# A change to a kernel

A Trainium2 kernel in raw Bass. Each change is traced through the code before it is run; then its result is given, and at the end why.

## The inputs

From the reference program:

~~~python
D_MODEL = 1024
BATCH = 1
SEQ = 1024
DEPTH = 1
CHUNK = 64
BLOCK = 128
N_META = 16
FRONT = BLOCK
META_START = FRONT - N_META
N_MIXERS = 3
SB_DIM = 128
SB_HEADS = D_MODEL // SB_DIM
DIFF_DIM = 128
DIFF_HEADS = D_MODEL // (2 * DIFF_DIM)
SWA_DIM = 64
SWA_Q_HEADS = D_MODEL // SWA_DIM
SWA_KV_HEADS = SWA_Q_HEADS // 8
SWA_GROUP = SWA_Q_HEADS // SWA_KV_HEADS
WINDOW = 128
WINDOW_CHUNKS = WINDOW // CHUNK
D_FF = 2816
ROPE_THETA = 10000.0
RMS_EPS = 1e-5
NEG = -1e30
HI = lax.Precision.HIGHEST
kernel_name = "hybrid_stickbreak_diff_swa_macaron"
_drawn_inputs = setup_inputs
def setup_inputs(seed: int = 0) -> dict:
    key = jax.random.key(seed)
    ks = jax.random.split(key, 19)
    n_sb = len(range(0, DEPTH, N_MIXERS))
    n_diff = len(range(1, DEPTH, N_MIXERS))
    n_swa = len(range(2, DEPTH, N_MIXERS))
    def normal(k, shape, scale):
        return scale * jax.random.normal(k, shape, jnp.float32)
    def gain(k, shape):
        return 1.0 + 0.02 * jax.random.normal(k, shape, jnp.float32)
    swa_cols = (SWA_Q_HEADS + 2 * SWA_KV_HEADS) * SWA_DIM
    return {
        "x": normal(ks[0], (BATCH, SEQ, D_MODEL), 1.0),
        "meta_tokens": normal(ks[1], (N_META, D_MODEL), 1.0),
        "ffn1_norm": gain(ks[2], (DEPTH, D_MODEL)),
        "ffn1_w_in": normal(ks[3], (DEPTH, D_MODEL, 2 * D_FF), D_MODEL ** -0.5),
        "ffn1_w_out": normal(ks[4], (DEPTH, D_FF, D_MODEL), D_FF ** -0.5),
        "mix_norm": gain(ks[5], (DEPTH, D_MODEL)),
        "ffn2_norm": gain(ks[6], (DEPTH, D_MODEL)),
        "ffn2_w_in": normal(ks[7], (DEPTH, D_MODEL, 2 * D_FF), D_MODEL ** -0.5),
        "ffn2_w_out": normal(ks[8], (DEPTH, D_FF, D_MODEL), D_FF ** -0.5),
        "sb_w_qkv": normal(ks[9], (n_sb, D_MODEL, 3 * SB_HEADS * SB_DIM), D_MODEL ** -0.5),
        "sb_w_o": normal(ks[10], (n_sb, SB_HEADS * SB_DIM, D_MODEL), D_MODEL ** -0.5),
        "diff_w_qkv": normal(ks[11], (n_diff, D_MODEL, 3 * DIFF_HEADS * 2 * DIFF_DIM), D_MODEL ** -0.5),
        "diff_lambda": normal(ks[12], (n_diff, 4, DIFF_DIM), 0.1),
        "diff_subln": gain(ks[13], (n_diff, 2 * DIFF_DIM)),
        "diff_w_o": normal(ks[14], (n_diff, DIFF_HEADS * 2 * DIFF_DIM, D_MODEL), D_MODEL ** -0.5),
        "swa_w_qkv": normal(ks[15], (n_swa, D_MODEL, swa_cols), D_MODEL ** -0.5),
        "swa_sinks": normal(ks[16], (n_swa, SWA_Q_HEADS), 0.5),
        "swa_w_o": normal(ks[17], (n_swa, SWA_Q_HEADS * SWA_DIM, D_MODEL), D_MODEL ** -0.5),
        "final_norm": gain(ks[18], (D_MODEL,)),
    }
def setup_inputs(seed=0):
    import zlib
    import numpy as np
    out = dict(_drawn_inputs(seed))
    spreads = {}
    factors = {'meta_tokens': 3.045,
     'ffn1_norm': 6.193,
     'mix_norm': 4.176,
     'ffn2_norm': 8.0,
     'final_norm': 2.901}
    for name, (base, spread) in spreads.items():
        noise = np.random.default_rng([zlib.crc32(name.encode()), seed]).standard_normal(out[name].shape)
        drawn = base * np.exp(spread * noise) if base else spread * noise
        out[name] = __import__('jax').numpy.asarray(drawn.astype(out[name].dtype))
    for name, factor in factors.items():
        out[name] = (out[name] * factor).astype(out[name].dtype)
    return out
~~~

## The kernel

This version passes the check below. Parts that the changes do not touch are left out, as marked.

~~~python
from contextlib import ExitStack
import concourse.bass as bass
from concourse import mybir
F32 = mybir.dt.float32
F32R = mybir.dt.float32r
ALU = mybir.AluOpType
ACT = mybir.ActivationFunctionType
P = 128
BANK = 512
FRAMES, META, D_MODEL = 1024, 16, 1024
TOKENS = FRAMES + META
KT = D_MODEL // P
D_FF = 2816
FF_PAIRS = D_FF // (2 * P)
FF_TILES = D_FF // P
HK = KT // 2
HEADS = 8
EPS = 1e-5
Q_SCALE = float(P) ** -0.5
NEG = -1e30
ALL_CHUNKS = [(0, 348), (348, 348), (696, 344)]
FRAME_CHUNKS = [(0, BANK), (BANK, BANK)]
HALF = (TOKENS // 2, FRAMES // 2)
UNIT_CHUNKS = (2, 1)
PRODUCTS = 7
LAST = PRODUCTS * (FF_TILES - 1)
TARGETS = "abcdadc"
SLOT_OF = (0, 1, 2, 3, 4, 5, 3)
UNIT_BANKS = ({"a": 0, "b": 6, "c": 2, "d": 4}, {"a": 0, "b": 1, "c": 2, "d": 5})
INPUT_OF = (0, 4, 1, 2, 5, 6, 3)
MADE = (1, 3, 5, 4, 6, 7, 8)
MAKES = 8
BY_DVE = (1, 3)
BUFFERS = 10
def input_los(m):
    by_dve = sum(i % PRODUCTS in BY_DVE for i in range(m))
    return by_dve, m - by_dve
META_TILE = FRAMES // P
X_TILES = [range(0, 5), range(5, META_TILE + 1)]
def attention_steps():
    steps = []
    for chunk in (1, 0):
        q_begin, q_end = chunk * BANK, (chunk + 1) * BANK
        for tile in range(q_end // P - 1, -1, -1):
            first = min(max(tile * P, q_begin), q_end - 2 * P)
            mask = None if tile * P < q_begin else P - (tile * P - first)
            steps.append((chunk, tile, first, q_end - first, mask))
        steps.append((chunk, META_TILE, q_begin, BANK, None))
    return steps
STEPS = attention_steps()
S = len(STEPS)
COMPLETIONS = sum(tile != META_TILE for _, tile, _, _, _ in STEPS)
LAST_OF_CHUNK = {chunk: max(t for t in range(S) if STEPS[t][0] == chunk) for chunk in (0, 1)}
SLOTS = S + 4
G_Q1, G_VT, G_K, G_O = 0, 1, 4, 7
K_ORDER = (2, 1, 0)
O_GROUPS, V_GROUPS = 16, 3
LAST_O_ORDER = [*range(KT, 2 * KT), *range(KT)]
LAST_O_BANKS = (6, 7, 0, 1)
LAST_O_SPLITS = (LAST_OF_CHUNK[1] + 2, S + 1)
LAST_O_AHEAD = 3
Q1_BANK, VT_BANKS, K_BANKS, V_BANKS = 7, (0, 1, 2), (6, 7, 3), (6, 7, 6)
FIRST_V_BANKS = (6, 7, 5)
Q0_BANK, O_BANK = 6, 7
VT_GROUPS = [(0, 4), (4, 8), (8, 9)]
V_FIRST_SLOT = KT + 1
V_SLOT = V_FIRST_SLOT + KT
OLD_GROUPS = V_GROUPS + G_O + V_GROUPS
GROUPS = G_O + O_GROUPS + V_GROUPS
def first_v_group(first):
    return G_O if first else G_O + O_GROUPS
def group_base(h):
    return V_GROUPS if isinstance(h, int) and h == 0 else GROUPS * h - (GROUPS - OLD_GROUPS)
GROUPS_BEFORE_LAST_O = GROUPS * HEADS - (GROUPS - OLD_GROUPS) - V_GROUPS
def completions_before(t):
    return sum(STEPS[s][1] != META_TILE for s in range(t))
def pool_splits(c, kt):
    return kt % 2 == 1
def wait(engine, semaphore, value):
    if isinstance(value, int) and value <= 0:
        return
    engine.wait_ge(semaphore, value)
def build(nc, x, meta, gains_in, w1_in, w1_out, w2_in, w2_out, w_qkv, w_o, g_final, out):
    ctx = ExitStack()
    with ctx:
        def sbuf(name, shape, dtype):
            return ctx.enter_context(nc.sbuf_tensor(name, shape, dtype))
        def sem(name):
            return ctx.enter_context(nc.semaphore(name))
        h = sbuf("h", [P, KT, TOKENS], F32)
        arena = sbuf("arena", [P, 35360], F32R)
        scratch = sbuf("scratch", [P, 8320], F32)
# ... lines 93 to 101 left out
        psum = ctx.enter_context(nc.psum_tensor("psum", [P, 8, BANK], F32))
        hidden_dram = nc.dram_tensor("hidden", (FF_TILES * P, TOKENS), F32).ap()
        def piece(arena, at, *dims):
            size = 1
            for n in dims:
                size *= n
            flat = arena[:, at:at + size]
            if len(dims) == 2:
                return flat.rearrange("p (a b) -> p a b", a=dims[0])
            if len(dims) == 3:
                return flat.rearrange("p (a b c) -> p a b c", a=dims[0], b=dims[1])
            if len(dims) == 4:
                return flat.rearrange("p (a b c d) -> p a b c d", a=dims[0], b=dims[1], c=dims[2])
            return flat
        def banks(n, at):
            if UNIT_CHUNKS[n] == 1:
                return psum[:, at, 0:HALF[n]]
            return psum[:, at:at + 2, 0:HALF[n] // 2]
        def flat(n, ap):
            return ap if UNIT_CHUNKS[n] == 1 else ap.rearrange("p (c w) -> p c w", c=UNIT_CHUNKS[n])
        def target(n, name):
            return banks(n, UNIT_BANKS[n][name])
        u_hi = piece(arena, 0, KT, TOKENS)
        u_lo = piece(arena, KT * TOKENS, KT, TOKENS)
        work = arena[:, 2 * KT * TOKENS:]
        x_tiles = piece(scratch, 0, 4, D_MODEL)
        sq_half = [piece(scratch, 4096, 3, HALF[n]) for n in range(2)]
        parts = [piece(scratch, 3072, BUFFERS, HALF[n]) for n in range(2)]
        sq = piece(scratch, 4096, 3, BANK)
        rstd = piece(scratch, 5632, 2, BANK)
        un = piece(scratch, 6656, 3, BANK)
        raw_gu = piece(scratch, 0, 2, KT, P)
        a11, a12 = raw_gu[:, 0, 0:HK], raw_gu[:, 0, HK:KT]
        a21, a22 = raw_gu[:, 1, 0:HK], raw_gu[:, 1, HK:KT]
        s3 = piece(scratch, 2048, HK, P)
        s2 = piece(scratch, 2560, HK, P)
        xy, c22, g0, g1, u0 = (scratch[:, 3072 + 520 * j:3072 + 520 * (j + 1)] for j in range(5))
        raw_d = piece(scratch, 0, 2, D_MODEL)
        raw_h = piece(scratch, 5672, 2, TOKENS)
        stage_a = piece(scratch, 0, 2, D_MODEL)
        zs = piece(scratch, 2048, 4, BANK)
        sp = piece(scratch, 4096, 3, BANK)
        wf = piece(scratch, 5632, 2, BANK)
# ... lines 145 to 149 left out
        def region(j):
            at = 6 * 1024 + (PRODUCTS - 1 - j) * 4160
            return arena[:, at:at + 4160]
        def inputs(n, j):
            return region(j)[:, 0:2 * HK * HALF[n]].rearrange("p (a k t) -> p a k t", a=2, k=HK)
# ... lines 155 to 167 left out
        w_lo = piece(work, 17696, 2, BANK)
# ... lines 169 to 214 left out
        CONSTANTS = 8
        NORM_BANKS = ((2, 4), (0, 1, 2), (3, 4))
        def ffn_over(engine, n):
            chunks = len(ALL_CHUNKS) if n == 0 else len(FRAME_CHUNKS)
            engine.wait_ge(ffns[n]["added"], FF_PAIRS * chunks * KT)
        def split_through(engine, m):
            by_pool = sum(pool_splits(i // KT, i % KT) for i in range(m + 1))
            wait(engine, norms[1]["lo"], m + 1 - by_pool)
            wait(engine, norms[1]["lo_pool"], by_pool)
        def norm_over(engine):
            split_through(engine, KT * len(ALL_CHUNKS) - 1)
        def inputs_made(engine, n, m):
            by_dve, by_pool = input_los(m)
            wait(engine, norms[2 * n]["lo"], by_dve)
            wait(engine, norms[2 * n]["lo_pool"], by_pool)
# ... lines 230 to 232 left out
            def load_x(t):
                rows = META if t == META_TILE else P
                src = meta[:, :] if t == META_TILE else x[t * P:(t + 1) * P, :]
                if t >= 4:
                    sp_eng.wait_ge(x_transposed, t - 3)
                sp_eng.dma_start(x_tiles[0:rows, t % 4, :], src).then_inc(x_loaded[t % 4], 16)
            def load_weights(n, u):
                s, w_in = ffns[n], (w1_in, w2_in)[n]
                gate = w_in[:, bass.ds(u * P, P)].rearrange("(k p) f -> p k f", p=P)
                up = w_in[:, bass.ds((u + FF_TILES) * P, P)].rearrange("(k p) f -> p k f", p=P)
                if not isinstance(u, int):
                    sp_eng.wait_ge(s["mixed"], 4 * u)
                sp_eng.dma_start(raw_gu[:, 0], gate).then_inc(s["w_loaded"], 16)
                if not isinstance(u, int):
                    sp_eng.wait_ge(s["w_lo"], PRODUCTS * u - 2)
                sp_eng.dma_start(raw_gu[:, 1], up).then_inc(s["w_loaded"], 16)
            def store_hidden(n, u):
                s, half = ffns[n], HALF[n]
                rows = hidden_dram[bass.ds(u * P, P), :]
                sp_eng.wait_ge(s["hid0"], u + 1)
                sp_eng.dma_start(rows[:, 0:half], u0[:, 0:half]).then_inc(s["hid_stored"], 16)
                sp_eng.wait_ge(s["hid1"], u + 1)
                sp_eng.dma_start(rows[:, half:2 * half], c22[:, 0:half]).then_inc(s["hid_stored"], 16)
            def load_down(n, i):
                s, w_out = ffns[n], (w1_out, w2_out)[n]
                down = w_out[bass.ds(i * (2 * P), 2 * P), :].rearrange("(t p) d -> p t d", p=P)
                sp_eng.dma_start(raw_d, down).then_inc(s["d_loaded"], 16)
            def load_hidden(n, i):
                s = ffns[n]
                rows = hidden_dram[bass.ds(i * (2 * P), 2 * P), 0:2 * HALF[n]].rearrange("(t p) d -> p t d", p=P)
                sp_eng.dma_start(raw_h[:, :, 0:2 * HALF[n]], rows).then_inc(s["h_loaded"], 16)
# ... lines 264 to 287 left out
            def load_a(unit, kind, head):
                slot = unit[0] % 2
                if kind == 3:
                    src = w_o[bass.ds(head * P, P), :]
                else:
                    src = w_qkv[:, bass.ds((head + kind * HEADS) * P, P)].rearrange("(k p) f -> p k f", p=P)
                dst = stage_a[:, slot, :]
                if kind != 3:
                    dst = dst.rearrange("p (k f) -> p k f", k=KT)
                wait(sp_eng, a_split, unit[0] - 1 + 4 * unit[1])
                sp_eng.dma_start(dst, src).then_inc(a_loaded[slot], 16)
# ... lines 299 to 319 left out
        def _(pool):
            nc.gpsimd.memset(ident[:], 0.0).then_inc(const_set, 1)
            nc.gpsimd.memset(ones[:], 1.0).then_inc(const_set, 1)
            nc.gpsimd.memset(h[:, 0, 0:3 * P], 0.0).then_inc(const_set, 1)
            pool.wait_ge(const_set, 3)
            nc.gpsimd.affine_select(out=ident[:], in_=ident[:], compare_op=ALU.not_equal, fill=1.0, base=0,
# ... lines 326 to 332 left out
            pool.wait_ge(const_set, 4)
            nc.gpsimd.tensor_copy(ident_r[:], ident[:]).then_inc(const_set, 1)
            def norm_lo(c):
                s, (at, cols) = norms[1], ALL_CHUNKS[c]
                for kt in range(KT):
                    if pool_splits(c, kt):
                        m = c * KT + kt
                        pool.wait_ge(s["hi"], m + 1)
                        nc.gpsimd.tensor_tensor(u_lo[:, kt, at:at + cols], un[:, m % 3, 0:cols],
                                                u_hi[:, kt, at:at + cols].bitcast(F32), ALU.subtract)\
                            .then_inc(s["lo_pool"], 1)
            def ffn(n):
                s, half = ffns[n], HALF[n]
                sources = (a11, s2, a21, s3, a12, a22, s2)
                def weight_lo(v, count):
                    slot = ring[:, SLOT_OF[v]]
                    pool.wait_ge(s["w_hi"], count)
                    nc.gpsimd.tensor_tensor(slot[:, 1], sources[v], slot[:, 0].bitcast(F32), ALU.subtract)\
                        .then_inc(s["w_lo"], 1)
                def mix(out, in0, in1, op):
                    nc.gpsimd.tensor_tensor(out, in0, in1, op).then_inc(s["mixed"], 1)
                def down_lo(i, j):
                    pool.wait_ge(s["d_hi"], i + 1)
                    nc.gpsimd.tensor_tensor(wd[j][:, 1], raw_d, wd[j][:, 0].bitcast(F32), ALU.subtract)\
                        .then_inc(s["d_lo"], 1)
                def hidden_lo(i, j):
                    pool.wait_ge(s["h_hi"], i + 1)
                    nc.gpsimd.tensor_tensor(hid[j][1][:, :, 0:2 * half], raw_h[:, :, 0:2 * half],
                                            hid[j][0][:, :, 0:2 * half].bitcast(F32), ALU.subtract)\
                        .then_inc(s["h_lo"], 1)
                if n == 1:
                    pool.wait_ge(w_done, S * HEADS)
                pool.wait_ge(s["w_loaded"], 32)
                mix(s3, a11, a21, ALU.subtract)
                pool.wait_ge(s["mixed"], 1)
                mix(a21, a21, a22, ALU.add)
                pool.wait_ge(s["mixed"], 2)
                mix(s2, a21, a11, ALU.subtract)
                weight_lo(0, 1)
                weight_lo(1, 2)
                weight_lo(2, 3)
                weight_lo(4, 4)
                pool.wait_ge(s["w_lo"], 4)
                mix(s2, a12, s2, ALU.subtract)
                weight_lo(5, 5)
                for p in range(HK):
                    for e in range(PRODUCTS):
                        if e in BY_DVE:
                            continue
                        m = PRODUCTS * p + e
                        v = inputs(n, INPUT_OF.index(e))
                        pool.wait_ge(norms[2 * n]["hi"], m + 1)
                        nc.gpsimd.tensor_tensor(v[:, 1, p], parts[n][:, m % BUFFERS], v[:, 0, p].bitcast(F32),
                                                ALU.subtract).then_inc(norms[2 * n]["lo_pool"], 1)
                with pool.Fori(0, FF_TILES - 1) as u:
                    for at, v in enumerate((3, 0, 6, 1, 2, 4, 5)):
                        weight_lo(v, PRODUCTS * u + 6 + at)
                weight_lo(3, LAST + 6)
                down_lo(0, 0)
                weight_lo(6, LAST + 7)
                hidden_lo(0, 0)
                with pool.Fori(0, FF_PAIRS // 2) as i:
                    for j in (1, 0):
                        down_lo(2 * i + 2 - j, j)
                        hidden_lo(2 * i + 2 - j, j)
            ffn(0)
            def split_weights(unit, kind):
                dst = (wq, w_kv, w_kv, wo)[kind]
                src = stage_a[:, unit[0] % 2, :]
                if kind != 3:
                    src = src.rearrange("p (k f) -> p k f", k=KT)
                pool.wait_ge(a_hi, unit[0] + 1 + 4 * unit[1])
                nc.gpsimd.tensor_tensor(dst[:, 1], src, dst[:, 0].bitcast(F32), ALU.subtract)\
                    .then_inc(a_split, 1)
            def split_last(half):
                pool.wait_ge(a_hi, 4 * HEADS + half)
                nc.gpsimd.tensor_tensor(wo_last[half][:, 1], stage_a[:, 1, half * BANK:(half + 1) * BANK],
                                        wo_last[half][:, 0].bitcast(F32), ALU.subtract).then_inc(a_split, 1)
# ... lines 411 to 444 left out
        def _(act):
            def take_high(c):
                for t in X_TILES[c]:
                    cols = META if t == META_TILE else P
                    act.wait_ge(x_transposed, t + 1)
                    src = psum[:, 6 * (t % 2) + 1, :].rearrange("p (k c) -> p k c", k=4)[:, :, 0:cols]
                    nc.scalar.activation(h[:, 4:8, t * P:t * P + cols], src, ACT.Copy).then_inc(h_high, 1)
                act.wait_ge(h_high, X_TILES[c][-1] + 1)
                act.wait_ge(h_low, X_TILES[c][-1] + 1)
            def norm(chunks, tile_ready, meanwhile):
                s = norms[1]
                def square(c, kt):
                    m, (at, cols) = c * KT + kt, chunks[c]
                    wait(act, s["summed"], m - 2)
                    nc.scalar.activation(sq[:, m % 3, 0:cols], h[:, kt, at:at + cols], ACT.Square)\
                        .then_inc(s["squared"], 1)
                def root(c):
                    cols = chunks[c][1]
                    act.wait_ge(s["summed"], KT * (c + 1))
                    if c >= 2:
                        act.wait_ge(s["un"], KT * (c - 1))
                    nc.scalar.activation(rstd[:, c % 2, 0:cols], psum[:, NORM_BANKS[1][c], 0:cols], ACT.Sqrt,
                                         scale=1.0 / D_MODEL, bias=eps[:, 0:1]).then_inc(s["root"], 1)
                def hi(c, kt):
                    m, (at, cols) = c * KT + kt, chunks[c]
                    act.wait_ge(s["un"], m + 1)
                    nc.scalar.activation(u_hi[:, kt, at:at + cols], un[:, m % 3, 0:cols], ACT.Copy)\
                        .then_inc(s["hi"], 1)
                nc.scalar.preload_act_table(ACT.Sqrt)
                ahead = len(chunks) - 1
# ... lines 475 to 492 left out
            def norm_halves(n, tile_ready, meanwhile):
                s, half = norms[2 * n], HALF[n]
                def square(c, kt):
                    m = c * KT + kt
                    wait(act, s["summed"], m - 2)
                    nc.scalar.activation(sq_half[n][:, m % 3], h[:, kt, c * half:(c + 1) * half], ACT.Square)\
                        .then_inc(s["squared"], 1)
                def root(c):
                    act.wait_ge(s["summed"], KT * (c + 1))
                    sums = banks(n, NORM_BANKS[2 * n][c])
                    nc.scalar.activation(sums, sums, ACT.Sqrt, scale=1.0 / D_MODEL, bias=eps[:, 0:1])\
                        .then_inc(s["root"], 1)
                nc.scalar.preload_act_table(ACT.Sqrt)
                for c in range(2):
                    for kt in range(KT):
                        tile_ready(c, kt)
                        square(c, kt)
                    if c == 0 and n == 1:
                        meanwhile()
                    root(c)
                if n == 0:
                    meanwhile()
                for p in range(HK):
                    for e in range(PRODUCTS):
                        m = PRODUCTS * p + e
                        v = inputs(n, INPUT_OF.index(e))
                        act.wait_ge(s["un"], MAKES * p + MADE[e])
                        nc.scalar.activation(v[:, 0, p], parts[n][:, m % BUFFERS], ACT.Copy).then_inc(s["hi"], 1)
            def weight_hi(n, v):
                source = (a11, s2, a21, s3, a12, a22, s2)[v]
                nc.scalar.activation(ring[:, SLOT_OF[v], 0], source, ACT.Copy).then_inc(ffns[n]["w_hi"], 1)
            def first_weights(n):
                def split():
                    s = ffns[n]
                    if n == 1:
                        act.wait_ge(q0_grouped, HEADS)
                    act.wait_ge(s["w_loaded"], 32)
                    weight_hi(n, 0)
                    act.wait_ge(s["mixed"], 3)
                    for v in (1, 2, 4, 5):
                        weight_hi(n, v)
                return split
            def ffn(n):
                s, half = ffns[n], HALF[n]
                def product_over(u, v):
                    act.wait_ge(s["used"], PRODUCTS * u + v + 1)
                def copy_x(u):
                    product_over(u, 0)
                    wait(act, s["c12"], u)
                    nc.scalar.activation(flat(n, xy[:, 0:half]), target(n, "a"), ACT.Copy).then_inc(s["x_copied"], 1)
                def silu_first(u):
                    product_over(u, 4)
                    nc.scalar.activation(flat(n, g0[:, 0:half]), target(n, "a"), ACT.Silu).then_inc(s["silu0"], 1)
                def silu_second(u):
                    act.wait_ge(s["c12"], u + 1)
                    nc.scalar.activation(g1[:, 0:half], g1[:, 0:half], ACT.Silu).then_inc(s["silu1"], 1)
                def down_hi(i, j):
                    act.wait_ge(s["d_loaded"], 16 * i + 16)
                    nc.scalar.activation(wd[j][:, 0], raw_d, ACT.Copy).then_inc(s["d_hi"], 1)
                def hidden_hi(i, j):
                    act.wait_ge(s["h_loaded"], 16 * i + 16)
                    nc.scalar.activation(hid[j][0][:, :, 0:2 * half], raw_h[:, :, 0:2 * half], ACT.Copy)\
                        .then_inc(s["h_hi"], 1)
                def unit(u, first, last):
                    if not first:
                        act.wait_ge(s["used"], PRODUCTS * u)
                    weight_hi(n, 3)
                    copy_x(u)
                    if not last:
                        act.wait_ge(s["w_loaded"], 32 * u + 64)
                        weight_hi(n, 0)
                    else:
                        down_hi(0, 0)
                    act.wait_ge(s["mixed"], 4 * u + 4)
                    product_over(u, 3)
                    weight_hi(n, 6)
                    if last:
                        hidden_hi(0, 0)
                    silu_first(u)
                    if not last:
                        act.wait_ge(s["mixed"], 4 * u + 7)
                        for v in (1, 2, 4, 5):
                            product_over(u, v)
                            weight_hi(n, v)
                    silu_second(u)
# ... lines 578 to 596 left out
            def split_weights(unit, kind):
                dst = (wq, w_kv, w_kv, wo)[kind]
                src = stage_a[:, unit[0] % 2, :]
                if kind != 3:
                    src = src.rearrange("p (k f) -> p k f", k=KT)
                act.wait_ge(a_loaded[unit[0] % 2], 16 * (unit[0] // 2 + 1) + 32 * unit[1])
                nc.scalar.activation(dst[:, 0], src, ACT.Copy).then_inc(a_hi, 1)
            def split_last(half):
                act.wait_ge(a_loaded[1], 16 * 2 + 32 * (HEADS - 1))
                nc.scalar.activation(wo_last[half][:, 0], stage_a[:, 1, half * BANK:(half + 1) * BANK], ACT.Copy)\
                    .then_inc(a_hi, 1)
            def head(hd, first, last):
                base = group_base(hd)
                def group_ready(g):
                    act.wait_ge(grouped, base + g + 1)
# ... lines 612 to 626 left out
                for s in range(SLOTS):
# ... lines 628 to 657 left out
                    for chunk, slot in ((1, LAST_OF_CHUNK[1] + 5), (0, SLOTS - 1)):
                        if s == slot:
                            act.wait_ge(weighed, S * hd + LAST_OF_CHUNK[chunk] + 1)
                            nc.scalar.activation(o[:, 0, chunk * BANK:(chunk + 1) * BANK], psum[:, 4 + chunk, :],
                                                 ACT.Copy).then_inc(o_hi_done, 1)
                if not first:
                    group_ready(G_O + O_GROUPS - 1)
                if not last:
                    split_weights((5, hd), 3)
            def split_first_weights():
                split_weights((0, 0), 2)
                split_weights((1, 0), 0)
            def h_ready(c, kt):
                act.wait_ge(ffns[0]["added"], KT * (len(ALL_CHUNKS) * (FF_PAIRS - 1) + c) + kt + 1)
            norm(ALL_CHUNKS, h_ready, split_first_weights)
            nc.scalar.preload_act_table_set("natural_log_exp_and_others")
# ... lines 674 to 677 left out
            def h_ready_2(c, kt):
                act.wait_ge(evacuated, GROUPS_BEFORE_LAST_O + KT * c + kt + 1)
# ... lines 680 to 682 left out
            for t in range(FRAMES // P):
                for half in range(2):
                    m = 2 * t + half
                    act.wait_ge(out_transposed, m + 1)
                    wait(act, out_squared, m - 1)
                    nc.scalar.activation(square_out[:, m % 2, :], psum[:, m % 8, :], ACT.Square,
                                         accum_out=stats[:, t, half:half + 1]).then_inc(out_squared, 1)
# ... lines 690 to 693 left out
        def _(dve):
            nc.vector.memset(eps[:], EPS).then_inc(eps_set, 1)
            for t in range(META_TILE + 1):
                cols = META if t == META_TILE else P
                dve.wait_ge(x_transposed, t + 1)
                src = psum[:, 6 * (t % 2), :].rearrange("p (k c) -> p k c", k=4)[:, :, 0:cols]
                nc.vector.tensor_copy(h[:, 0:4, t * P:t * P + cols], src).then_inc(h_low, 1)
            def norm(chunks, chunk_ready, between):
                s = norms[1]
                def lo(c, kt):
                    if pool_splits(c, kt):
                        return
                    m, (at, cols) = c * KT + kt, chunks[c]
                    dve.wait_ge(s["hi"], m + 1)
                    nc.vector.tensor_tensor(u_lo[:, kt, at:at + cols], un[:, m % 3, 0:cols],
                                            u_hi[:, kt, at:at + cols].bitcast(F32), ALU.subtract)\
                        .then_inc(s["lo"], 1)
                for c, (at, cols) in enumerate(chunks):
                    dve.wait_ge(s["root"], c + 1)
                    nc.vector.reciprocal(rstd[:, c % 2, 0:cols], rstd[:, c % 2, 0:cols]).then_inc(s["rstd"], 1)
                    dve.wait_ge(s["rstd"], c + 1)
                    chunk_ready(c)
# ... lines 716 to 721 left out
                                                       scalar=gains[:, 1, kt:kt + 1], in1=rstd[:, c % 2, 0:cols],
                                                       op0=ALU.mult, op1=ALU.mult).then_inc(s["un"], 1)
                        if kt:
                            lo(c, kt - 1)
                    lo(c, KT - 1)
                norm_over(dve)
            def norm_halves(n):
                s, half = norms[2 * n], HALF[n]
                for c in range(2):
                    sums = banks(n, NORM_BANKS[2 * n][c])
                    dve.wait_ge(s["root"], c + 1)
                    nc.vector.reciprocal(sums, sums).then_inc(s["rstd"], 1)
                dve.wait_ge(s["rstd"], 2)
                for p in range(HK):
                    made = MAKES * p
                    b11, t1, b12, b22, t2, b21, t4 = (parts[n][:, (PRODUCTS * p + e) % BUFFERS] for e in range(PRODUCTS))
                    def free(e):
                        inputs_made(dve, n, PRODUCTS * p + e - BUFFERS + 1)
                    def rows(out, kt, c):
                        nc.vector.scalar_tensor_tensor(out=flat(n, out), in0=flat(n, h[:, kt, c * half:(c + 1) * half]),
                                                       scalar=gains[:, 2 * n, kt:kt + 1],
                                                       in1=banks(n, NORM_BANKS[2 * n][c]),
                                                       op0=ALU.mult, op1=ALU.mult).then_inc(s["un"], 1)
                    def combine(out, in0, in1, after):
                        dve.wait_ge(s["un"], made + after)
                        nc.vector.tensor_tensor(out, in0, in1, ALU.subtract).then_inc(s["un"], 1)
                    def lo(e):
                        m = PRODUCTS * p + e
                        v = inputs(n, INPUT_OF.index(e))
                        dve.wait_ge(s["hi"], m + 1)
                        nc.vector.tensor_tensor(v[:, 1, p], parts[n][:, m % BUFFERS], v[:, 0, p].bitcast(F32),
                                                ALU.subtract).then_inc(s["lo"], 1)
                    free(2)
                    rows(b11, p, 0)
                    rows(b12, p, 1)
                    combine(t1, b12, b11, 2)
                    free(3)
                    rows(b22, HK + p, 1)
                    combine(b12, b22, b12, 4)
                    free(4)
                    combine(t2, b22, t1, 4)
                    free(5)
                    rows(b21, HK + p, 0)
                    free(6)
                    combine(t4, b21, t2, 7)
                    for e in BY_DVE:
                        lo(e)
            def add_share(n, chunks, i, c, dt):
                (at, cols), m = chunks[c], c * KT + dt
                dve.wait_ge(ffns[n]["down"], KT * len(chunks) * i + m + 1)
                nc.vector.scalar_tensor_tensor(out=h[:, dt, at:at + cols], in0=psum[:, 4 + m % 4, 0:cols],
                                               scalar=0.5, in1=h[:, dt, at:at + cols],
                                               op0=ALU.mult, op1=ALU.add).then_inc(ffns[n]["added"], 1)
            def ffn(n, chunks):
                s, half = ffns[n], HALF[n]
                def add(out, in0, bank, done):
                    nc.vector.tensor_tensor(flat(n, out[:, 0:half]), flat(n, in0[:, 0:half]), target(n, bank), ALU.add)\
                        .then_inc(s[done], 1)
                def mix(out, in0, in1, op):
                    nc.vector.tensor_tensor(out, in0, in1, op).then_inc(s["mixed"], 1)
                def product_over(u, v):
                    dve.wait_ge(s["used"], PRODUCTS * u + v + 1)
                def unit(u, first, last):
                    product_over(u, 1)
                    dve.wait_ge(s["x_copied"], u + 1)
                    add(xy, xy, "b", "y")
                    if not first:
                        dve.wait_ge(s["hid_stored"], 32 * u)
                    dve.wait_ge(s["y"], u + 1)
                    product_over(u, 3)
                    add(c22, xy, "d", "w")
                    dve.wait_ge(s["w"], u + 1)
                    add(c22, c22, "c", "c22")
                    if not last:
                        dve.wait_ge(s["w_loaded"], 32 * u + 64)
                        dve.wait_ge(s["w_lo"], PRODUCTS * u + 6)
                        mix(s3, a11, a21, ALU.subtract)
                        dve.wait_ge(s["mixed"], 4 * u + 5)
                        mix(a21, a21, a22, ALU.add)
                        dve.wait_ge(s["mixed"], 4 * u + 6)
                        dve.wait_ge(s["w_lo"], PRODUCTS * u + 8)
                        mix(s2, a21, a11, ALU.subtract)
                    product_over(u, 5)
                    add(u0, xy, "d", "c21")
                    dve.wait_ge(s["silu0"], u + 1)
                    dve.wait_ge(s["c21"], u + 1)
                    nc.vector.tensor_tensor(u0[:, 0:half], g0[:, 0:half], u0[:, 0:half], ALU.mult).then_inc(s["hid0"], 1)
                    if not last:
                        dve.wait_ge(s["w_lo"], PRODUCTS * u + 11)
                        mix(s2, a12, s2, ALU.subtract)
                    product_over(u, 6)
                    add(g1, xy, "c", "c12")
                    dve.wait_ge(s["silu1"], u + 1)
                    nc.vector.tensor_tensor(c22[:, 0:half], g1[:, 0:half], c22[:, 0:half], ALU.mult).then_inc(s["hid1"], 1)
                unit(0, first=True, last=False)
                with dve.Fori(1, FF_TILES - 1) as u:
                    unit(u, first=False, last=False)
                unit(FF_TILES - 1, first=False, last=True)
                def shares(i, last=False):
                    for c in range(len(chunks) - (1 if last and n == 0 else 0)):
                        for dt in range(KT):
                            add_share(n, chunks, i, c, dt)
                with dve.Fori(0, FF_PAIRS - 1) as i:
                    shares(i)
                shares(FF_PAIRS - 1, last=True)
            def take_v(c, groups_before, banks=V_BANKS):
                at, cols = ALL_CHUNKS[c]
                dve.wait_ge(grouped, groups_before + c + 1)
                nc.vector.tensor_copy(v_t[:, at:at + cols], psum[:, banks[c], 0:cols]).then_inc(evacuated, 1)
            def head(hd, first, last):
                base = group_base(hd)
                def group_ready(g):
                    dve.wait_ge(grouped, base + g + 1)
                def lo(dst, src, hi, scale=None, freed=evacuated):
                    if scale is None:
                        done = nc.vector.tensor_tensor(dst, src, hi.bitcast(F32), ALU.subtract)
                    else:
                        done = nc.vector.scalar_tensor_tensor(out=dst, in0=src, scalar=scale, in1=hi.bitcast(F32),
                                                              op0=ALU.mult, op1=ALU.subtract)
                    done.then_inc(freed, 1)
# ... lines 842 to 899 left out
            def add_output(g, bank):
                dt, chunk = g % KT, 1 - g // KT
                cols = slice(chunk * BANK, (chunk + 1) * BANK)
                nc.vector.tensor_tensor(h[:, dt, cols], psum[:, bank, :], h[:, dt, cols], ALU.add)\
                    .then_inc(evacuated, 1)
# ... lines 905 to 909 left out
            def ffn_added(c):
                dve.wait_ge(ffns[0]["added"], KT * (len(ALL_CHUNKS) * (FF_PAIRS - 1) + c + 1))
# ... lines 912 to 919 left out
            def add_last_output(n):
                g = LAST_O_ORDER[n]
                dve.wait_ge(grouped, GROUPS_BEFORE_LAST_O + n + 1)
                add_output(g, LAST_O_BANKS[n % len(LAST_O_BANKS)])
# ... lines 924 to 928 left out
            def scale_rows(t):
                if t >= 4:
                    dve.wait_ge(out_stored[t % 4], 16 * (t // 4))
                dve.wait_ge(out_rstd, t + 1)
                for half in range(2):
                    cols = slice(half * BANK, (half + 1) * BANK)
                    nc.vector.scalar_tensor_tensor(out=out_tiles[:, t % 4, cols], in0=psum[:, (2 * t + half) % 8, :],
                                                   scalar=stats[:, t, 3:4], in1=gain_row[:, cols],
                                                   op0=ALU.mult, op1=ALU.mult).then_inc(out_scaled, 1)
            for t in range(FRAMES // P):
# ... lines 939 to 943 left out
                dve.wait_ge(out_root, t + 1)
                nc.vector.reciprocal(stats[:, t, 3:4], stats[:, t, 3:4]).then_inc(out_rstd, 1)
            scale_rows(FRAMES // P - 1)
        @block.tensor
        def _(pe):
            def product(dst, w_halves, x_halves, start, stop):
                (wh, wl), (xh, xl) = w_halves, x_halves
                nc.tensor.matmul(dst, wh, xh, start=start, stop=False, skip_group_check=True)
                nc.tensor.matmul(dst, wh, xl, start=False, stop=False, skip_group_check=True)
                return nc.tensor.matmul(dst, wl, xh, start=False, stop=stop, skip_group_check=True)
            def transpose_x(c):
                for t in X_TILES[c]:
                    rows = META if t == META_TILE else P
                    pe.wait_ge(x_loaded[t % 4], 16 * (t // 4 + 1))
                    if t >= 2:
                        pe.wait_ge(h_low, t - 1)
                        pe.wait_ge(h_high, t - 1)
                    for kt in range(KT):
                        dst = psum[:, 6 * (t % 2) + kt // 4, (kt % 4) * P:(kt % 4) * P + rows]
                        last = nc.tensor.transpose(dst, x_tiles[0:rows, t % 4, kt * P:(kt + 1) * P],
                                                   ident[0:rows, 0:rows])
                    last.then_inc(x_transposed, 1)
# ... lines 966 to 981 left out
                    last.then_inc(s["summed"], 1)
            def ffn(n, chunks):
                s, adds = ffns[n], KT * len(chunks)
                cols = HALF[n] // UNIT_CHUNKS[n]
                def multiply(v, kts):
                    slot, ins = ring[:, SLOT_OF[v]], inputs(n, v)
                    for c in range(UNIT_CHUNKS[n]):
                        dst = psum[:, UNIT_BANKS[n][TARGETS[v]] + c, 0:cols]
                        at = slice(c * cols, (c + 1) * cols)
                        for kt in kts:
                            last = product(dst, (slot[:, 0, kt], slot[:, 1, kt]), (ins[:, 0, kt, at], ins[:, 1, kt, at]),
                                           start=v < 4 and kt == 0, stop=(v in (1, 4, 5, 6)) and kt == HK - 1)
                    if kts[-1] == HK - 1:
                        last.then_inc(s["used"], 1)
                def unit(u, first):
                    if first:
                        pe.wait_ge(s["w_lo"], 2)
                        for kt in range(HK):
                            inputs_made(pe, n, PRODUCTS * kt + 5)
                            multiply(0, [kt])
                            multiply(1, [kt])
                        inputs_made(pe, n, PRODUCTS * HK)
                    else:
                        pe.wait_ge(s["w_lo"], PRODUCTS * u)
                        pe.wait_ge(s["silu0"], u)
                        multiply(0, range(HK))
                        pe.wait_ge(s["w_lo"], PRODUCTS * u + 2)
                        pe.wait_ge(s["y"], u)
                        multiply(1, range(HK))
                    pe.wait_ge(s["w_lo"], PRODUCTS * u + 3)
                    wait(pe, s["c12"], u)
                    multiply(2, range(HK))
                    pe.wait_ge(s["w_lo"], PRODUCTS * u + 6)
                    wait(pe, s["c21"], u)
                    multiply(3, range(HK))
                    pe.wait_ge(s["x_copied"], u + 1)
                    multiply(4, range(HK))
                    pe.wait_ge(s["w"], u + 1)
                    multiply(5, range(HK))
                    if isinstance(u, int) and u == FF_TILES - 1:
                        pe.wait_ge(s["w_lo"], PRODUCTS * FF_TILES)
                    else:
                        pe.wait_ge(s["w_lo"], PRODUCTS * u + 8)
                    pe.wait_ge(s["c22"], u + 1)
                    multiply(6, range(HK))
# ... lines 1027 to 1059 left out
            def output_group(g, bank, last=False):
                dt, chunk = g % KT, 1 - g // KT
                cols, d = slice(chunk * BANK, (chunk + 1) * BANK), slice(dt * P, (dt + 1) * P)
                w = wo[:, :, d]
                if last:
                    w = wo_last[dt // 4][:, :, dt % 4 * P:(dt % 4 + 1) * P]
                product(psum[:, bank, :], (w[:, 0], w[:, 1]),
                        (o[:, 0, cols], o[:, 1, cols]), start=True, stop=True).then_inc(grouped, 1)
            def project(bank, w, at, cols, kts, done):
                for kt in kts:
                    last = product(psum[:, bank, 0:cols], (w[:, 0, kt, :], w[:, 1, kt, :]),
                                   (u_hi[:, kt, at:at + cols], u_lo[:, kt, at:at + cols]),
                                   start=kt == 0, stop=kt == KT - 1)
                if kts[-1] == KT - 1:
                    last.then_inc(done, 1)
            def project_v(c):
                project(V_BANKS[c], w_kv, *ALL_CHUNKS[c], range(KT), grouped)
            def head(hd, first, last):
                base = group_base(hd)
                def bank_free(g):
                    pe.wait_ge(evacuated, base + g - 1)
# ... lines 1081 to 1113 left out
                def running_sum(t, triangle, start, stop):
                    chunk, tile, at, n, _ = STEPS[t]
                    rows = META if tile == META_TILE else P
                    at -= chunk * BANK
                    dst = psum[:, 2 + chunk, at:at + n]
                    nc.tensor.matmul(dst, triangle[0:rows, :], sp_hi[0:rows, t % 2, 0:n],
                                     start=start, stop=False, skip_group_check=True)
                    return nc.tensor.matmul(dst, triangle[0:rows, :], sp_lo[0:rows, t % 2, 0:n],
                                            start=False, stop=stop, skip_group_check=True)
# ... lines 1123 to 1202 left out
def kernel(**inputs):
# ... lines 1204 to 1216 left out
    args = [nc.dram_tensor(name, a.shape, mybir.dt.from_np(a.dtype), kind="ExternalInput").ap()
            for name, a in arrays.items()]
    out = nc.dram_tensor("out_dram", (FRAMES, D_MODEL), F32, kind="ExternalOutput").ap()
# ... lines 1220 to 1223 left out
~~~

## The check

Each version is built for the chip and then run in the instruction-level simulator with its race detector on. The run must end, and the outputs must be finite and agree with the reference within bounds. A version can fail by a data race, a semaphore race, a deadlock, NaN or inf, wrong values, a read of memory that it has not written, or a refusal by the build. The simulator fills memory that was never written with NaN and refuses most reads of bytes that still belong to an earlier tile.

## Change 1, to the kernel above

~~~diff
--- before.py
+++ after.py
@@ -26,12 +26,12 @@
 LAST = PRODUCTS * (FF_TILES - 1)
 TARGETS = "abcdadc"
 SLOT_OF = (0, 1, 2, 3, 4, 5, 3)
-UNIT_BANKS = ({"a": 0, "b": 6, "c": 2, "d": 4}, {"a": 0, "b": 1, "c": 2, "d": 5})
-INPUT_OF = (0, 4, 1, 2, 5, 6, 3)
-MADE = (1, 3, 5, 4, 6, 7, 8)
+UNIT_BANKS = ({"a": 0, "b": 6, "c": 2, "d": 4}, {"a": 1, "b": 2, "c": 3, "d": 5})
+INPUT_OF = (0, 6, 1, 2, 4, 5, 3)
+MADE = (1, 3, 5, 6, 7, 8, 8)
 MAKES = 8
-BY_DVE = (1, 3)
-BUFFERS = 10
+BY_DVE = (3, 6)
+BY_POOL = (0, 1, 2, 4, 5)
 def input_los(m):
     by_dve = sum(i % PRODUCTS in BY_DVE for i in range(m))
     return by_dve, m - by_dve
@@ -119,6 +119,10 @@
             return psum[:, at:at + 2, 0:HALF[n] // 2]
         def flat(n, ap):
             return ap if UNIT_CHUNKS[n] == 1 else ap.rearrange("p (c w) -> p c w", c=UNIT_CHUNKS[n])
+        def part(n, p, e):
+            if e in BY_DVE:
+                return banks(n, (0, 6)[BY_DVE.index(e)])
+            return flat(n, parts[n][:, p % 2 * len(BY_POOL) + BY_POOL.index(e)])
         def target(n, name):
             return banks(n, UNIT_BANKS[n][name])
         u_hi = piece(arena, 0, KT, TOKENS)
@@ -126,7 +130,7 @@
         work = arena[:, 2 * KT * TOKENS:]
         x_tiles = piece(scratch, 0, 4, D_MODEL)
         sq_half = [piece(scratch, 4096, 3, HALF[n]) for n in range(2)]
-        parts = [piece(scratch, 3072, BUFFERS, HALF[n]) for n in range(2)]
+        parts = [piece(scratch, 3072, 2 * len(BY_POOL), HALF[n]) for n in range(2)]
         sq = piece(scratch, 4096, 3, BANK)
         rstd = piece(scratch, 5632, 2, BANK)
         un = piece(scratch, 6656, 3, BANK)
@@ -376,13 +380,11 @@
                 mix(s2, a12, s2, ALU.subtract)
                 weight_lo(5, 5)
                 for p in range(HK):
-                    for e in range(PRODUCTS):
-                        if e in BY_DVE:
-                            continue
+                    for e in BY_POOL:
                         m = PRODUCTS * p + e
                         v = inputs(n, INPUT_OF.index(e))
                         pool.wait_ge(norms[2 * n]["hi"], m + 1)
-                        nc.gpsimd.tensor_tensor(v[:, 1, p], parts[n][:, m % BUFFERS], v[:, 0, p].bitcast(F32),
+                        nc.gpsimd.tensor_tensor(flat(n, v[:, 1, p]), part(n, p, e), flat(n, v[:, 0, p].bitcast(F32)),
                                                 ALU.subtract).then_inc(norms[2 * n]["lo_pool"], 1)
                 with pool.Fori(0, FF_TILES - 1) as u:
                     for at, v in enumerate((3, 0, 6, 1, 2, 4, 5)):
@@ -517,7 +519,7 @@
                         m = PRODUCTS * p + e
                         v = inputs(n, INPUT_OF.index(e))
                         act.wait_ge(s["un"], MAKES * p + MADE[e])
-                        nc.scalar.activation(v[:, 0, p], parts[n][:, m % BUFFERS], ACT.Copy).then_inc(s["hi"], 1)
+                        nc.scalar.activation(flat(n, v[:, 0, p]), part(n, p, e), ACT.Copy).then_inc(s["hi"], 1)
             def weight_hi(n, v):
                 source = (a11, s2, a21, s3, a12, a22, s2)[v]
                 nc.scalar.activation(ring[:, SLOT_OF[v], 0], source, ACT.Copy).then_inc(ffns[n]["w_hi"], 1)
@@ -734,38 +736,45 @@
                 dve.wait_ge(s["rstd"], 2)
                 for p in range(HK):
                     made = MAKES * p
-                    b11, t1, b12, b22, t2, b21, t4 = (parts[n][:, (PRODUCTS * p + e) % BUFFERS] for e in range(PRODUCTS))
+                    b11, t1, t3, b22, b21, t4, t2 = (part(n, p, e) for e in range(PRODUCTS))
                     def free(e):
-                        inputs_made(dve, n, PRODUCTS * p + e - BUFFERS + 1)
+                        if e in BY_DVE:
+                            wait(dve, s["lo"], len(BY_DVE) * (p - 1) + BY_DVE.index(e) + 1)
+                        else:
+                            wait(dve, s["lo_pool"], len(BY_POOL) * (p - 2) + BY_POOL.index(e) + 1)
                     def rows(out, kt, c):
-                        nc.vector.scalar_tensor_tensor(out=flat(n, out), in0=flat(n, h[:, kt, c * half:(c + 1) * half]),
+                        nc.vector.scalar_tensor_tensor(out=out, in0=flat(n, h[:, kt, c * half:(c + 1) * half]),
                                                        scalar=gains[:, 2 * n, kt:kt + 1],
                                                        in1=banks(n, NORM_BANKS[2 * n][c]),
                                                        op0=ALU.mult, op1=ALU.mult).then_inc(s["un"], 1)
                     def combine(out, in0, in1, after):
                         dve.wait_ge(s["un"], made + after)
                         nc.vector.tensor_tensor(out, in0, in1, ALU.subtract).then_inc(s["un"], 1)
-                    def lo(e):
-                        m = PRODUCTS * p + e
+                    def lo(p, e):
                         v = inputs(n, INPUT_OF.index(e))
-                        dve.wait_ge(s["hi"], m + 1)
-                        nc.vector.tensor_tensor(v[:, 1, p], parts[n][:, m % BUFFERS], v[:, 0, p].bitcast(F32),
+                        dve.wait_ge(s["hi"], PRODUCTS * p + e + 1)
+                        nc.vector.tensor_tensor(flat(n, v[:, 1, p]), part(n, p, e), flat(n, v[:, 0, p].bitcast(F32)),
                                                 ALU.subtract).then_inc(s["lo"], 1)
+                    free(0)
+                    rows(b11, p, 0)
                     free(2)
-                    rows(b11, p, 0)
-                    rows(b12, p, 1)
-                    combine(t1, b12, b11, 2)
+                    rows(t3, p, 1)
+                    if p:
+                        lo(p - 1, 6)
+                    free(1)
+                    combine(t1, t3, b11, 2)
                     free(3)
                     rows(b22, HK + p, 1)
-                    combine(b12, b22, b12, 4)
+                    combine(t3, b22, t3, 4)
+                    free(6)
+                    combine(t2, b22, t1, 4)
                     free(4)
-                    combine(t2, b22, t1, 4)
+                    rows(b21, HK + p, 0)
                     free(5)
-                    rows(b21, HK + p, 0)
-                    free(6)
                     combine(t4, b21, t2, 7)
-                    for e in BY_DVE:
-                        lo(e)
+                    lo(p, 3)
+                    if p == HK - 1:
+                        lo(p, 6)
             def add_share(n, chunks, i, c, dt):
                 (at, cols), m = chunks[c], c * KT + dt
                 dve.wait_ge(ffns[n]["down"], KT * len(chunks) * i + m + 1)
@@ -994,10 +1003,15 @@
                     if kts[-1] == HK - 1:
                         last.then_inc(s["used"], 1)
                 def unit(u, first):
-                    if first:
+                    if first and n == 0:
+                        pe.wait_ge(s["w_lo"], 2)
+                        inputs_made(pe, n, PRODUCTS * HK)
+                        for v in range(2):
+                            multiply(v, range(HK))
+                    elif first:
                         pe.wait_ge(s["w_lo"], 2)
                         for kt in range(HK):
-                            inputs_made(pe, n, PRODUCTS * kt + 5)
+                            inputs_made(pe, n, PRODUCTS * kt + PRODUCTS)
                             multiply(0, [kt])
                             multiply(1, [kt])
                         inputs_made(pe, n, PRODUCTS * HK)
~~~

### Trace

1. The diff, in order.
 - Constants: `UNIT_BANKS[1]` becomes a 1, b 2, c 3, d 5. `INPUT_OF`, `MADE` and `BY_DVE = (3, 6)` change, `BY_POOL` is new, and `BUFFERS` goes.
 - `part(n, p, e)`: e 3 lives at PSUM bank 0 and e 6 at bank 6 (bank pairs 0-1 and 6-7 for n = 0). The other e use ten SBUF buffers.
 - `parts` keeps ten buffers.
 - Pool and ACT take `part` and `flat`.
 - DVE `norm_halves`: new order, new `free`, and `lo(p, e)` with e 6 delayed into the next trip.
 - PE: for n = 0 the first unit waits for all inputs. For n = 1 it waits `PRODUCTS * kt + PRODUCTS`.

2. Meaning of the indices. The new tuple is `b11, t1, t3, b22, b21, t4, t2`. Old products 0..6 took e 0, 4, 1, 2, 5, 6, 3, which were b11, t2, t1, b22-b12, b21, t4, b22. New `INPUT_OF` (0, 6, 1, 2, 4, 5, 3) gives b11, t2, t1, t3, b21, t4, b22. The formulas are unchanged: t1 = b12-b11, t3 = b22-b12, t2 = b22-t1, t4 = b21-t2. The products get the same operands.

3. `un` counts per trip: b11 1, raw t3 2, t1 3, b22 4, final t3 5, t2 6, b21 7, t4 8. `MADE` waits are e0 1, e1 3, e2 5, e3 6, e4 7, e5 8, e6 8. Each is at or after the value's final write. In trip 2, for example, ACT takes e2 at 16 + 5 = 21, after the in-place subtract.

4. Can ACT read bank 0 or 6 while DVE is on it? The Trainium skill's PSUM page says two different engines in one bank and quadrant collide, even read against read.
 - b22 is read by DVE in t3 (5) and t2 (6), and ACT starts e3 at 6. What DVE then runs before `lo(p, 3)` is b21, which reads a norm bank, and t4, which reads bank 6.
 - `lo(p, 3)` waits `hi` 7p + 4, so ACT is off bank 0.
 - t2 is last read by t4 (8), and ACT starts e6 at 8.
 - DVE's next use of bank 6 is `lo(p - 1, 6)` in the next trip, waiting `hi` 7p, or `lo(p, 6)` at p = 3 waiting 28.
 - In between, DVE touches bank 0 and the norm banks (3, 4 for n = 1; pairs 2-3, 4-5 for n = 0).
 No overlap of ACT and DVE in a bank is possible.

5. Overwriting the PSUM parts. `lo` runs in the order (0,3), (0,6), (1,3), (1,6), ..., (3,3), (3,6).
 - `free(3)` at p = 1 waits 2·0 + 1 = 1, which is `lo(0,3)`. `free(6)` waits 2, which is `lo(0,6)`, issued earlier in the same trip.
 - At p = 3 the waits are 5 and 6, matched by `lo(2,3)` and `lo(2,6)`.
 - At p = 0 they are -1 and 0, and `wait` skips both.
 - No wait precedes its own increment on the DVE queue, and reaching `lo` implies ACT's `hi`.

6. The SBUF parts. The slot is `p % 2 * 5 + index`, so trip 2 reuses trip 0. `free(0)` at p = 2 waits `lo_pool` 1, `free(5)` waits 5; at p = 3 they wait 6 and 10. Pool runs e 0, 1, 2, 4, 5 in that order, so these are its subtracts of exactly that buffer, and each follows ACT's read through `hi`. At p = 1 the largest value is 5·(-1) + 5 = 0, skipped.
 DVE's own older reads: t4 of trip 0 reads b21 at `un` 8, and trip 1 has waited 8 + 7 before trip 2 writes that slot. t1 of trip 0 is read by t2 (6), equally behind.

7. Same-engine reads after writes, where the Vector page warns that queue order is not enough. t1 waits 2. Final t3 waits 4, past t1's read of raw t3 at 3. t2 waits 4, covering b22 and t1. t4 waits 7, covering b21 and t2. All are closed by `dve.wait_ge(s["un"], made + after)`.

8. Operand legality. A VectorE instruction may take at most one tensor from PSUM. `rows` has h in SBUF and the sums in PSUM, `combine(t3, b22, t3)` and `combine(t2, b22, t1)` have only b22 there, t4 has only t2, and `lo` only the part. PSUM writes are F32, four bytes. Pool sees only `BY_POOL` parts, all SBUF. Shapes for n = 0 are [128, 2, 260] everywhere, since `part`, `flat` and `banks` agree; for n = 1 they are [128, 512].

9. Are banks 0 and 6 idle when DVE begins?
 - n = 0: transposes used 0, 1, 6, 7. DVE waits both roots. Squares over both halves need every tile of h, hence DVE's and ACT's copies out, and `summed` 16 precedes `root(1)`.
 - n = 1: last-output banks 6, 7, 0, 1 are read by `add_last_output`. `h_ready_2` ties squares to `evacuated` through all 16 groups, so root 2 follows them. The running sums in 2 and 3 lie upstream of those outputs by data.
 The body of `sums` and the top-level PE calls are partly left out; nothing printed puts another writer there.

10. PE against the making of inputs.
 - n = 0 writes a into 0-1 and b into 6-7, the very banks of the parts. `inputs_made(pe, n, 28)` asks `lo` 8 and `lo_pool` 20, the last of each, so PE starts after every DVE and ACT access.
 - n = 1 overlaps, writing banks 1 and 2 while DVE and ACT use 0, 6, 3, 4: disjoint. At kt = 0 it waits `lo` 2 and `lo_pool` 5; `lo(0,6)` covers product 1's input. At kt = 3 it waits 8 and 20.
 - Bank 3 is c, still the rstd during the making; product 2 runs after `inputs_made` 28, past the last `rows`.
 DVE waits nothing of PE inside this loop, so no cycle arises.

11. Does `copy_x(0)` overwrite buffer 0, since `xy` also starts at 3072? It waits `used` 1, posted with kt = 3, which for n = 1 follows the wait for 28 and for n = 0 too. All Pool reads have ended. The parts end at 3072 + 5200 = 8272 of 8320, as before.

12. The down shares use banks 4..7. The changed a, b, c of n = 1 lie in 1..3, and d stays 5, so the printed side gains no conflict. The down code itself is left out. `start=v < 4 and kt == 0` resets each new bank, so DVE's former data in 0 and 6 is not added.

13. Forecast: no fault stands in the printed lines. The riskiest access is ACT reading b22 in bank 0 beside DVE, closed by `MADE[3] = 6` and `dve.wait_ge(s["hi"], PRODUCTS * p + e + 1)`; next is PE's entry into banks 0 and 6 at n = 0, closed by the full `inputs_made`. What remains is in left-out lines. The version should pass.

Verdict before the run: it passes the check (chance of passing: 88 in 100).

### Result

The version passed the check. It also gave the right result on a Trainium2 chip.

## Why change 1 passed

A near version failed with a data race:

~~~text
PsumBankConflict: PSUM bank conflict (core 0): DVE READ(psum) and the earlier Activation READ(psum) both use PSUM bank 1, partitions 0-31, and nothing orders them: the earlier instruction is Activation instruction #34 and engine DVE is only synchronized with Activation instructions through #27.
Prior Instruction I-833 : ACT Activation wait:S[norm0_un]>=3 out=[dt.float32r@arena_set+22784:[[35360, 128], [1, 520]]] in=[dt.float32@psum_set:[[4096, 128], [1, 520]], 0, 1, 0] func=ActivationFunctionType.Copy  update:S[norm0_hi]++1
[cut]
~~~

From that version to this one (the hunks that bear on the fault; 3 others are left out):

~~~diff
--- before.py
+++ after.py
@@ -27,10 +27,10 @@
 TARGETS = "abcdadc"
 SLOT_OF = (0, 1, 2, 3, 4, 5, 3)
-UNIT_BANKS = ({"a": 0, "b": 6, "c": 2, "d": 4}, {"a": 0, "b": 1, "c": 2, "d": 5})
-INPUT_OF = (0, 4, 1, 2, 5, 6, 3)
-MADE = (1, 3, 5, 4, 6, 7, 8)
+UNIT_BANKS = ({"a": 0, "b": 6, "c": 2, "d": 4}, {"a": 1, "b": 2, "c": 3, "d": 5})
+INPUT_OF = (0, 6, 1, 2, 4, 5, 3)
+MADE = (1, 3, 5, 6, 7, 8, 8)
 MAKES = 8
-BY_DVE = (1, 4)
-BY_POOL = (0, 2, 3, 5, 6)
+BY_DVE = (3, 6)
+BY_POOL = (0, 1, 2, 4, 5)
 def input_los(m):
     by_dve = sum(i % PRODUCTS in BY_DVE for i in range(m))
@@ -120,15 +120,8 @@
         def flat(n, ap):
             return ap if UNIT_CHUNKS[n] == 1 else ap.rearrange("p (c w) -> p c w", c=UNIT_CHUNKS[n])
-        def spread(at, cols):
-            return psum[:].rearrange("p b c -> p (b c)")[:, at:at + cols]
         def part(n, p, e):
             if e in BY_DVE:
-                return spread((0, 6)[BY_DVE.index(e)] * BANK if n == 0 else (6, 7)[BY_DVE.index(e)] * BANK, HALF[n])
-            return parts[n][:, p % 2 * len(BY_POOL) + BY_POOL.index(e)]
-        def b12_part(n):
-            if n == 1:
-                return psum[:, 2, :]
-            pairs = psum[:].rearrange("p (h b) c -> p h (b c)", h=4)
-            return pairs[:, 0:4:3, HALF[0]:HALF[0] + HALF[0] // 2]
+                return banks(n, (0, 6)[BY_DVE.index(e)])
+            return flat(n, parts[n][:, p % 2 * len(BY_POOL) + BY_POOL.index(e)])
         def target(n, name):
             return banks(n, UNIT_BANKS[n][name])
@@ -744,13 +737,12 @@
                 for p in range(HK):
                     made = MAKES * p
-                    b11, t1, t3, b22, t2, b21, t4 = (part(n, p, e) for e in range(PRODUCTS))
-                    b12 = b12_part(n)
+                    b11, t1, t3, b22, b21, t4, t2 = (part(n, p, e) for e in range(PRODUCTS))
                     def free(e):
                         if e in BY_DVE:
-                            wait(dve, s["hi"], PRODUCTS * (p - 1) + e + 1)
+                            wait(dve, s["lo"], len(BY_DVE) * (p - 1) + BY_DVE.index(e) + 1)
                         else:
                             wait(dve, s["lo_pool"], len(BY_POOL) * (p - 2) + BY_POOL.index(e) + 1)
                     def rows(out, kt, c):
-                        nc.vector.scalar_tensor_tensor(out=out if c == 1 and kt < HK else flat(n, out), in0=flat(n, h[:, kt, c * half:(c + 1) * half]),
+                        nc.vector.scalar_tensor_tensor(out=out, in0=flat(n, h[:, kt, c * half:(c + 1) * half]),
                                                        scalar=gains[:, 2 * n, kt:kt + 1],
                                                        in1=banks(n, NORM_BANKS[2 * n][c]),
@@ -758,30 +750,30 @@
                     def combine(out, in0, in1, after):
                         dve.wait_ge(s["un"], made + after)
-                        if b12 in (in0, in1):
-                            out, in0, in1 = (x if x is b12 else flat(n, x) for x in (out, in0, in1))
                         nc.vector.tensor_tensor(out, in0, in1, ALU.subtract).then_inc(s["un"], 1)
-                    def lo(e):
-                        m = PRODUCTS * p + e
+                    def lo(p, e):
                         v = inputs(n, INPUT_OF.index(e))
-                        dve.wait_ge(s["hi"], m + 1)
-                        nc.vector.tensor_tensor(v[:, 1, p], part(n, p, e), v[:, 0, p].bitcast(F32),
+                        dve.wait_ge(s["hi"], PRODUCTS * p + e + 1)
+                        nc.vector.tensor_tensor(flat(n, v[:, 1, p]), part(n, p, e), flat(n, v[:, 0, p].bitcast(F32)),
                                                 ALU.subtract).then_inc(s["lo"], 1)
                     free(0)
                     rows(b11, p, 0)
-                    rows(b12, p, 1)
+                    free(2)
+                    rows(t3, p, 1)
+                    if p:
+                        lo(p - 1, 6)
                     free(1)
-                    combine(t1, b12, b11, 2)
+                    combine(t1, t3, b11, 2)
                     free(3)
                     rows(b22, HK + p, 1)
-                    free(2)
-                    combine(t3, b22, b12, 4)
+                    combine(t3, b22, t3, 4)
+                    free(6)
+                    combine(t2, b22, t1, 4)
                     free(4)
-                    combine(t2, b22, t1, 4)
+                    rows(b21, HK + p, 0)
                     free(5)
-                    rows(b21, HK + p, 0)
-                    free(6)
                     combine(t4, b21, t2, 7)
-                    for e in BY_DVE:
-                        lo(e)
+                    lo(p, 3)
+                    if p == HK - 1:
+                        lo(p, 6)
             def add_share(n, chunks, i, c, dt):
                 (at, cols), m = chunks[c], c * KT + dt
~~~

The tightest place is ACT reading a PSUM part while DVE uses the same bank. Of the parts, PSUM now holds only b22 and t2; the norm sums are in other banks. `MADE = (1, 3, 5, 6, 7, 8, 8)` delays ACT's copy of b22 to count 6, where t2, DVE's last reader before `lo`, has finished. The copy of t2 waits for 8, after t4. Each `lo` then waits `PRODUCTS * p + e + 1`, and `free(3)` and `free(6)` wait on `lo`, so no DVE access to these banks overlaps ACT's copy.

The near version shows the opposite. Its `BY_DVE = (1, 4)` put t1 in 520 contiguous columns from bank 0: 512 there and eight in bank 1. Raw b12 lay in banks 1 and 7 from column 8. ACT's `norm0_un>=3` over 520 columns at offset 0 is the copy of t1. DVE then ran `combine(t3, b22, b12, 4)`, likely the named reader, waiting only on `un`; t2 would next have read t1 itself. Disjoint columns give no protection: the message applies the rule per bank, and the Trainium skill's PSUM page includes reads against reads. Here raw b12 stands in the SBUF part of t3, and `banks(n, ...)` gives each PSUM part banks of its own.

The trace in hindsight. Step 4 decided it: it followed b22 to count 6 and t2 to count 8 and placed DVE's remaining reads behind `hi`, which is the order the near version lacked for t1 and b12. Recounted: `free` waits of 5 and 6 at p = 3, SBUF waits of 6 and 10, 8 plus 20 inputs, and a parts end at 8272 all agree with the code. Step 9's claim that no other writer uses banks 0 and 6 rests partly on left-out calls, and step 12 leaves the down code open; the pass settles both doubts for the simulator, and the right result was also obtained on a chip.

To carry over. When intermediates move into PSUM and another engine copies them, compare bank by bank, reads included: each of the producer's reads in that bank, not only the write, must be finished before the copy or itself wait for the copy, and a tail spilling into the next bank counts.
